# A change to a kernel

A Trainium2 kernel in raw Bass. Each change is traced through the code before it is run; then its result is given, and at the end why.

## The inputs

From the reference program:

~~~python
D_MODEL = 1024
BATCH = 1
SEQ = 128
DEPTH = 1
DEC_BATCH = 1
DEC_SEQ = 512
PAST_LEN = 256
GRID_W = 64
NA_HEADS = 8
HEAD_DIM = 64
NA_WIDTH = NA_HEADS * HEAD_DIM
WIN_ROWS = 8
WIN_COLS = 16
POOL_WINDOWS = (2, 4, 8, 16)
N_POOL_GROUPS = 4
POOL_GROUP_DIM = 128
POOL_WIDTH = N_POOL_GROUPS * POOL_GROUP_DIM
POOL_OUT_DIM = D_MODEL // N_POOL_GROUPS
N_EXPERTS = 16
CAPACITY_FACTOR = 2
D_EXPERT = 2752
N_MOD = 6
Q_BLOCK = 128
IN_WIDTH = 3 * NA_WIDTH + POOL_WIDTH + 2 * D_MODEL
EPS = 1e-6
NEG_INF = -1e30
kernel_name = "hybrid_na_pool_ecmoe_diffusion_step"
_drawn_inputs = setup_inputs
def setup_inputs(seed: int = 0) -> dict:
    key = jax.random.key(seed)
    ks = jax.random.split(key, 24)
    def nrm(k, shape, s):
        return jax.random.normal(k, shape, jnp.float32) * s
    return {
        'x_prompt': nrm(ks[0], (BATCH, SEQ, D_MODEL), 1.0),
        'x_sample': nrm(ks[1], (DEC_BATCH, DEC_SEQ, D_MODEL), 1.0),
        'cache_k': nrm(ks[2], (DEC_BATCH, DEPTH, PAST_LEN, NA_HEADS, HEAD_DIM), 1.0),
        'cache_v': nrm(ks[3], (DEC_BATCH, DEPTH, PAST_LEN, NA_HEADS, HEAD_DIM), 1.0),
        'c': nrm(ks[4], (DEC_BATCH, D_MODEL), 1.0),
        'c_ctx': nrm(ks[5], (D_MODEL,), 1.0),
        'norm1_g': 1.0 + nrm(ks[6], (DEPTH, D_MODEL), 0.02),
        'norm2_g': 1.0 + nrm(ks[7], (DEPTH, D_MODEL), 0.02),
        'w_ada': nrm(ks[8], (DEPTH, D_MODEL, N_MOD * D_MODEL), 0.5 * D_MODEL ** -0.5),
        'b_ada': nrm(ks[9], (DEPTH, N_MOD * D_MODEL), 0.02),
        'w_in': nrm(ks[10], (DEPTH, D_MODEL, IN_WIDTH), D_MODEL ** -0.5),
        'q_norm_g': 1.0 + nrm(ks[11], (DEPTH, HEAD_DIM), 0.02),
        'k_norm_g': 1.0 + nrm(ks[12], (DEPTH, HEAD_DIM), 0.02),
        'rpb': nrm(ks[13], (DEPTH, NA_HEADS, 2 * WIN_ROWS - 1, 2 * WIN_COLS - 1), 0.1),
        'w_att_proj': nrm(ks[14], (DEPTH, NA_WIDTH, D_MODEL), NA_WIDTH ** -0.5),
        'w_pool': nrm(ks[15], (DEPTH, N_POOL_GROUPS, POOL_GROUP_DIM, POOL_OUT_DIM), POOL_GROUP_DIM ** -0.5),
        'pool_scale': 1.0 + nrm(ks[16], (DEPTH, D_MODEL), 0.02),
        'w_out': nrm(ks[17], (DEPTH, D_MODEL, D_MODEL), D_MODEL ** -0.5),
        'w_router': nrm(ks[18], (DEPTH, D_MODEL, N_EXPERTS), D_MODEL ** -0.5),
        'w_gate_e': nrm(ks[19], (DEPTH, N_EXPERTS, D_MODEL, D_EXPERT), D_MODEL ** -0.5),
        'w_up_e': nrm(ks[20], (DEPTH, N_EXPERTS, D_MODEL, D_EXPERT), D_MODEL ** -0.5),
        'w_down_e': nrm(ks[21], (DEPTH, N_EXPERTS, D_EXPERT, D_MODEL), D_EXPERT ** -0.5),
    }
def setup_inputs(seed=0):
    import zlib
    import numpy as np
    out = dict(_drawn_inputs(seed))
    spreads = {}
    factors = {'cache_k': 5.817,
     'cache_v': 4.794,
     'norm1_g': 2.865,
     'norm2_g': 8.0,
     'q_norm_g': 8.0,
     'k_norm_g': 3.116,
     'rpb': 200.0,
     'pool_scale': 8.0}
    for name, (base, spread) in spreads.items():
        noise = np.random.default_rng([zlib.crc32(name.encode()), seed]).standard_normal(out[name].shape)
        drawn = base * np.exp(spread * noise) if base else spread * noise
        out[name] = __import__('jax').numpy.asarray(drawn.astype(out[name].dtype))
    for name, factor in factors.items():
        out[name] = (out[name] * factor).astype(out[name].dtype)
    return out
~~~

## The kernel

This version passes the check below. Parts that the changes do not touch are left out, as marked.

~~~python
from contextlib import ExitStack
import numpy as np
import concourse.bass as bass
from concourse import mybir
D = 1024
KD = D // 128
LAT, CTX = 512, 128
TOK = LAT + CTX
NT = TOK // 128
GRID_W, GRID_R = 64, 8
H, DH = 8, 64
PAST = 256
NE = 16
F = 2752
CAP_L, CAP_C = 2 * LAT // NE, 2 * CTX // NE
SLOTS = CAP_L + CAP_C
FC = 512
NCH = -(-F // FC)
NFB = -(-F // 128)
RING = 6
SLOT = KD * 512
PIECE = SLOT // 2
WBUF = 3
STREAM = 3
EPS = 1e-6
UNITS = 4 * H
WINDOW_BASE = (0, 8, 24, 32)
BIAS_VARIANT = (0, 1, 1, 2)
POOL_HALO = 8
ADA1 = [("ada", n) for n in range(4)]
QKV = [("in", 1), ("in", 0), ("in", 2)]
GATES = [("in", n) for n in range(3, 8)]
ADA2 = [("ada", n) for n in range(4, 12)]
TAIL = [("att", 0), ("out", 0), ("out", 1)]
CHUNKS = ADA1 + QKV + GATES + ADA2 + TAIL
C_QKV, C_GATES, C_ADA2, C_TAIL = 4, 7, 12, 20
USES = [len([i for i in range(len(CHUNKS)) if i % STREAM == s]) if s < STREAM else 0 for s in range(RING)]
def start(c):
    return 0 if c == 0 else F - (NCH - c) * FC
def width(c):
    return start(c + 1) - start(c) if c + 1 < NCH else FC
def fblocks(c):
    w = width(c)
    n = 128 if w % 128 == 0 else w // 2
    return [(f, n) for f in range(0, w, n)]
ORDER = [("gate", 0), ("up", 0)]
for _c in range(1, NCH):
    ORDER += [("gate", _c), ("up", _c), ("down", _c - 1)]
ORDER += [("down", NCH - 1)]
PIECES = []
for _j, (_kind, _c) in enumerate(ORDER):
    if _kind == "down":
        _n = len(fblocks(_c))
        PIECES += [(_j, _kind, _c, b, 2) for b in range(0, _n, 2)]
# ... lines 55 to 58 left out
NP = len(PIECES)
assert NP % WBUF == 0 and len(ORDER) % RING == 0
FIRST = {p[1:3]: min(i for i, q in enumerate(PIECES) if q[1:3] == p[1:3]) for p in PIECES}
LAST = {p[1:3]: max(i for i, q in enumerate(PIECES) if q[1:3] == p[1:3]) for p in PIECES}
SCALE_AT = 1
SCATTER_AT = 4
def step_kernel(nc, a, out):
    f32, f32r, u32 = mybir.dt.float32, mybir.dt.float32r, mybir.dt.uint32
    ALU = mybir.AluOpType
    ACT = mybir.ActivationFunctionType
    AX = mybir.AxisListType.X
# ... lines 70 to 80 left out
    NR = H * 15 * 31
    with ExitStack() as ctx:
        top = [-(-nc.sbuf_base // 64) * 64]
        def place(name, offset, shape, dt=f32):
            return nc.alloc_sbuf_tensor_at(name, shape, dt, offset=offset)
        def sb(name, shape, dt=f32):
            n = 4 * int(np.prod(shape[1:]))
            top[0] += -(-n // 32) * 32
            return place(name, top[0] - -(-n // 32) * 32, shape, dt)
        def sem(name):
            return ctx.enter_context(nc.semaphore(name))
        rpb_pad = nc.dram_tensor("rpb_pad", [1, NR + 32], f32, kind="Internal").ap()
        xn_rows = nc.dram_tensor("xn_rows", [TOK, D], f32, kind="Internal").ap()
# ... lines 94 to 115 left out
        x_rows = sb("x_rows", [SLOTS, D])
        xe_hi = sb("xe_hi", [128, KD, SLOTS], f32r)
        xe_lo = sb("xe_lo", [128, KD, SLOTS], f32r)
        hid = sb("hid", [SLOTS, 2, FC])
        hT_hi = sb("hT_hi", [128, 2, 4, SLOTS], f32r)
        hT_lo = sb("hT_lo", [128, 2, 4, SLOTS], f32r)
        y_f = sb("y_f", [128, D])
        y_hi = sb("y_hi", [SLOTS, D], f32r)
        y_lo = sb("y_lo", [SLOTS, D], f32r)
        back = sb("back", [SLOTS, TOK], f32r)
        iota = sb("iota", [SLOTS, TOK])
# ... lines 127 to 129 left out
        stream = [mixer[:, s * SLOT:(s + 1) * SLOT] for s in range(STREAM)]
        xe_f = y_f[:, 0:KD * SLOTS].rearrange("p (k s) -> p k s", s=SLOTS)
        def at(buf, start, *shape):
            n = 1
            for s in shape:
                n *= s
            v = buf[:, start:start + n]
            if len(shape) == 2:
                return v.rearrange("p (a b) -> p a b", b=shape[1])
            if len(shape) == 3:
                return v.rearrange("p (a b c) -> p a b c", b=shape[1], c=shape[2])
            return v
# ... lines 142 to 198 left out
        ps = ctx.enter_context(nc.psum_tensor("ps", [128, 8, 512], f32))
# ... lines 200 to 229 left out
        rows_saved = [sem("rows_saved0"), sem("rows_saved1")]
        gate2_ready, iota_loaded = sem("gate2_ready"), sem("iota_loaded")
        dve_step = sem("dve_step")
        hi_ready, lo_ready, pieces_used = sem("hi_ready"), sem("lo_ready"), sem("pieces_used")
        slots_refilled, gathers_begun = sem("slots_refilled"), sem("gathers_begun")
        place_ready, gathered, xe_turned = sem("place_ready"), sem("gathered"), sem("xe_turned")
        xe_scaled, xe_mod, xe_high, xe_ready = sem("xe_scaled"), sem("xe_mod"), sem("xe_high"), sem("xe_ready")
        silu_ready, h_done, h_turned = sem("silu_ready"), sem("h_done"), sem("h_turned")
        h_high, hT_ready = sem("h_high"), sem("hT_ready")
        y_scaled, y_high, y_ready = sem("y_scaled"), sem("y_high"), sem("y_ready")
        back_ready, scattered, added = sem("back_ready"), sem("scattered"), sem("added")
        block = ctx.enter_context(nc.Block())
        def chunk_read(i):
            if i < C_QKV:
                return mod_done, i + 1
            if i < C_GATES:
                return proj_done, NT * (i - C_QKV + 1)
            if i < C_ADA2:
                return gate_done, 4 * (i - C_GATES + 1)
            if i < C_TAIL:
                return mod_done, C_QKV + i - C_ADA2 + 1
            return (branches_done, KD) if i == C_TAIL else (out_done, NT)
        def chunk_slot(i):
            return stream[i % STREAM].rearrange("p (k n) -> p k n", n=512)
        def expert_dst(j):
            kind, c = ORDER[j]
            n = D if kind == "down" else width(c)
            blocks = len(fblocks(c)) if kind == "down" else KD
            return slots[j % RING][:, 0:blocks * n].rearrange("p (b n) -> p b n", n=n)
        def load_expert(eng, e, j, free_at=None):
            kind, c = ORDER[j]
            dst = expert_dst(j)
            if free_at is not None:
                eng.wait_ge(lo_ready, free_at)
                eng.sem_inc(slots_refilled, 1)
            if kind == "down":
                n = fblocks(c)[0][1]
                dst = dst[0:n]
                src = w_down[ds(e, 1), start(c):start(c) + width(c), :].rearrange("e (b p) n -> (e p) b n", p=n)
            else:
                w = w_gate if kind == "gate" else w_up
                src = w[ds(e, 1), :, :, start(c):start(c) + width(c)].rearrange("e p k f -> (e p) k f")
            eng.dma_start(dst, src).then_inc(slot_loaded[j % RING], 16)
        def arrived(e, j):
            return e * (16 * (len(ORDER) // RING)) + 16 * (USES[j % RING] + j // RING + 1)
        def piece_shape(p):
            j, kind, c, b0, nb = PIECES[p]
            return (fblocks(c)[0][1], nb * D) if kind == "down" else (128, nb * width(c))
        def piece(p):
            j, kind, c, b0, nb = PIECES[p]
            return expert_dst(j)[0:piece_shape(p)[0], b0:b0 + nb, :].rearrange("p b n -> p (b n)")
        def pieces_before(j):
            return len([p for p in PIECES if p[0] < j])
        @block.sync
        def _(sp):
            for r in range(GRID_R):
                sp.dma_start(x[r:128:GRID_R, 0:4, :], xs[r]).then_inc(x_loaded, 16)
            sp.dma_start(x[:, 4, :], a["x_prompt"][0]).then_inc(x_loaded, 16)
            for i, (kind, n) in enumerate(CHUNKS):
                if i >= STREAM:
                    sp.wait_ge(*chunk_read(i - STREAM))
                s = i % STREAM
                if kind == "att":
                    sp.dma_start(stream[s].rearrange("p (k n) -> p k n", n=D), w_att).then_inc(slot_loaded[s], 16)
                else:
                    w = {"ada": w_ada, "in": w_in, "out": w_out}[kind]
                    sp.dma_start(chunk_slot(i), w[:, :, n * 512:(n + 1) * 512]).then_inc(slot_loaded[s], 16)
                if i == 2:
                    sp.dma_start(k_past, a["cache_k"][0, 0].rearrange("(t p) h d -> p t (h d)", p=128)
                                 ).then_inc(past_loaded, 16)
                    sp.dma_start(v_past, a["cache_v"][0, 0].rearrange("(t p) h d -> p t (h d)", p=128)
                                 ).then_inc(past_loaded, 16)
                if i == C_QKV + 1:
                    sp.wait_ge(pad_written, 48)
                    for r in range(GRID_R):
                        for h in range(H):
                            src = bass.AP(rpb_pad.tensor, (h * 15 + 7 - r) * 31, [[1, 16], [31, GRID_R], [1, 48]])
                            sp.dma_start(rpb_wide[r:128:GRID_R, h], src).then_inc(wide_loaded, 16)
                if i == C_GATES + 1:
                    sp.wait_ge(bias_ready, 3)
                    sp.dma_start(w_pool, a["w_pool"][0].rearrange("g p n -> p g n")).then_inc(pool_loaded, 16)
            sp.wait_ge(gate_done, 20)
            sp.dma_start(w_router, a["w_router"][0].rearrange("(k p) n -> p k n", p=128)).then_inc(router_loaded, 16)
            sp.wait_ge(merged, KD)
            for j in (2, 3, 4, 5):
                load_expert(sp, 0, j)
            sp.wait_ge(out_done, NT)
            for j in (0, 1):
                load_expert(sp, 0, j)
            sp.wait_ge(best_ready, 1)
            sp.wait_ge(rows_saved[0], 16 * 3)
            sp.wait_ge(rows_saved[1], 16 * 2)
            sp.dma_start(iota[:, :], a["const_iota"]).then_inc(iota_loaded, 16)
            J = len(ORDER)
            with sp.Fori(0, NE - 1) as e:
                for j in range(RING, J + RING):
                    free_at = e * NP + pieces_before(j - RING + 1)
                    load_expert(sp, e + j // J, j % J, free_at)
            for j in range(RING, J):
                load_expert(sp, NE - 1, j, (NE - 1) * NP + pieces_before(j - RING + 1))
            sp.wait_ge(added, 1 + (NE + 1) * 2 * NT)
            for r in range(GRID_R):
                sp.dma_start(ys[r], x[r:128:GRID_R, 0:4, :]).then_inc(stored, 16)
            sp.dma_start(out["y_prompt"][0], x[:, 4, :]).then_inc(stored, 16)
            sp.wait_ge(stored, 16 * (GRID_R + 1 + 1))
            sp.wait_ge(kstate_stored, 16)
        @block.tensor
        def _(pe):
            mm, tr = nc.tensor.matmul, nc.tensor.transpose
            def chunk_arrived(i):
                pe.wait_ge(slot_loaded[i % STREAM], 16 * (i // STREAM + 1))
# ... lines 341 to 351 left out
            def modulation(i0, i1):
                for i in range(i0, i1):
                    chunk_arrived(i)
                    w = chunk_slot(i)
                    for b in range(4):
                        n = CHUNKS[i][1] * 4 + b
                        for k in range(KD):
                            last = mm(ps[:, 6, 2 * n:2 * n + 2], w[:, k, b * 128:(b + 1) * 128], condT[:, :, k],
                                      start=(k == 0), stop=(k == KD - 1))
                    last.then_inc(mod_done, 1)
# ... lines 362 to 400 left out
            NU = UNITS + 2
            for u in range(NU + 3):
# ... lines 403 to 427 left out
                if 2 <= u <= NU + 1:
                    m = u - 2
                    pe.wait_ge(probsT_ready, m + 1)
                    j = m // H
                    if m % H == 0 and j >= 2:
                        pe.wait_ge(att_scaled, j - 1)
                    if m < UNITS:
# ... lines 435 to 445 left out
                    last.then_inc(pv_done, 1)
                if u >= 3 and (u - 3) % H == H - 1 or u == NU + 2:
                    j = min((u - 3) // H, 4)
                    pe.wait_ge(att_scaled, j + 1)
# ... lines 450 to 535 left out
            def turn_gathered(e):
                pe.wait_ge(gathered, 16 * (e + 1))
                for d in range(KD):
                    last = tr(ps[:, d // 4 * 2, d % 4 * SLOTS:(d % 4 + 1) * SLOTS], x_rows[:, d * 128:(d + 1) * 128],
                              ident[0:SLOTS, 0:SLOTS])
                last.then_inc(xe_turned, 1)
            def turn_hidden(e, c):
                pe.wait_ge(h_done, e * NCH + c + 1)
                for b, (f, n) in enumerate(fblocks(c)):
                    last = tr(ps[0:n, 6, b * SLOTS:(b + 1) * SLOTS], hid[:, c % 2, f:f + n], ident[0:SLOTS, 0:SLOTS])
                last.then_inc(h_turned, 1)
            def scatter(e, i):
                pe.wait_ge(added, e * 2 * NT + i + 1)
                t, half = divmod(i, 2)
                for n, y in enumerate((y_hi, y_lo)):
                    last = mm(ps[:, 7, :], back[:, t * 128:(t + 1) * 128], y[:, half * 512:(half + 1) * 512],
                              start=(n == 0), stop=(n == 1))
                last.then_inc(scattered, 1)
            pe.wait_ge(gate2_ready, 1)
            turn_gathered(0)
            with pe.Fori(0, NE) as e:
                for p, (j, kind, c, b0, nb) in enumerate(PIECES):
                    hi, lo = w_hi[:, p % WBUF, :], w_lo[:, p % WBUF, :]
                    last_piece = p == LAST[kind, c]
                    if kind == "down":
                        if p == FIRST[kind, c]:
                            pe.wait_ge(hT_ready, e * NCH + c + 1)
                            if c == 0:
                                pe.wait_ge(y_scaled, e + 1)
                        kb = fblocks(c)[0][1]
                        first_of_all, last_of_all = c == 0 and b0 == 0, c == NCH - 1 and last_piece
                        pairs = [(hT_hi, hi), (hT_lo, hi)], [(hT_hi, lo)]
                        for part in range(2):
                            pe.wait_ge((hi_ready, lo_ready)[part], e * NP + p + 1)
                            for b in range(nb):
                                for half in range(2):
                                    for n, (h, w) in enumerate(pairs[part]):
                                        last = mm(ps[0:SLOTS, 4 + half, :], h[0:kb, c % 2, b0 + b, :],
                                                  w[0:kb, b * D + half * 512:b * D + (half + 1) * 512],
                                                  start=(first_of_all and part == 0 and b == 0 and n == 0),
                                                  stop=(last_of_all and part == 1 and b == nb - 1))
                    else:
                        bank, w0 = c % 2 + (2 if kind == "up" else 0), width(c)
                        if p == FIRST[kind, c]:
                            if c < 2:
                                pe.wait_ge(xe_ready, e + 1)
                            else:
                                pe.wait_ge(h_done, e * NCH + c - 1)
                        pairs = [(xe_hi, hi), (xe_lo, hi)], [(xe_hi, lo)]
                        for part in range(2):
                            pe.wait_ge((hi_ready, lo_ready)[part], e * NP + p + 1)
                            for b in range(nb):
                                for n, (h, w) in enumerate(pairs[part]):
                                    last = mm(ps[0:SLOTS, bank, 0:w0], h[:, b0 + b, :], w[:, b * w0:(b + 1) * w0],
                                              start=(b0 + b == 0 and part == 0 and n == 0),
                                              stop=(last_piece and part == 1 and b == nb - 1))
                    last.then_inc(pieces_used, 1)
                    if 0 <= p - SCATTER_AT < 2 * NT:
                        if p == SCATTER_AT:
                            pe.wait_ge(y_ready, e + 1)
                            pe.wait_ge(back_ready, e + 1)
                        scatter(e, p - SCATTER_AT)
                    if kind == "gate" and c >= 1 and last_piece:
                        turn_hidden(e, c - 1)
                    if (kind, c) == ("up", NCH - 1) and last_piece:
                        turn_gathered(e + 1)
                    if (kind, c) == ("down", NCH - 2) and last_piece:
                        turn_hidden(e, NCH - 1)
            pe.wait_ge(y_ready, NE + 1)
            pe.wait_ge(back_ready, NE + 1)
            for i in range(2 * NT):
                scatter(NE, i)
        @block.scalar
        def _(act):
            A = nc.scalar.activation
            pieces = [("c", 0), ("c_ctx", 8), ("norm1_g", 16), ("norm2_g", 24), ("pool_scale", 32), ("b_ada", 40)]
            for name, r in pieces:
                src = a[name] if name == "c_ctx" else a[name][0]
                act.dma_start(rows[r:r + src.shape[0] // 128, :], src.rearrange("(k p) -> k p", p=128)
                              ).then_inc(rows_loaded, 16)
            for i, name in enumerate(("q_norm_g", "k_norm_g")):
                for half in range(2):
                    act.dma_start(rows[88 + i:89 + i, half * DH:(half + 1) * DH], a[name]).then_inc(rows_loaded, 16)
            act.dma_start(keep[:, :], a["const_keep"]).then_inc(consts_loaded, 16)
            act.dma_start(misc[:, 4096:4544], a["const_mixer"]).then_inc(consts_loaded, 16)
            act.dma_start(kg_row, a["k_norm_g"].broadcast_to([128, DH])).then_inc(consts_loaded, 16)
            act.dma_start(rpb_pad[:, 16:16 + NR], rpb_flat).then_inc(pad_written, 16)
            act.dma_start(rpb_pad[:, 0:16], rpb_flat[:, 0:16]).then_inc(pad_written, 16)
            act.dma_start(rpb_pad[:, 16 + NR:32 + NR], rpb_flat[:, NR - 16:NR]).then_inc(pad_written, 16)
            act.wait_ge(x_loaded, 16 * (GRID_R + 1))
            for t in range(NT):
                A(xn[t % 2], x[:, t, :], ACT.Square, accum_out=ss1[:, t:t + 1]).then_inc(squared1, 1)
                act.wait_ge(squared1, t + 1)
            act.wait_ge(ms1_ready, 1)
            A(rs1, ss1, ACT.Sqrt).then_inc(root1, 1)
            act.wait_ge(vec_ready, 1)
            A(sigT, vecT[:, 0:2 * KD], ACT.Sigmoid).then_inc(cond_sig, 1)
            for t in range(NT):
                act.wait_ge(x_turned, t + 1)
                b = 2 * (t % 3)
                A(hT[:, :, t * 128:(t + 1) * 128].rearrange("p (a k) n -> p a k n", a=2),
                  ps[:, b:b + 2, :].rearrange("p a (k n) -> p a k n", n=128), ACT.Copy).then_inc(h_copied, 1)
            for t in range(2):
                act.wait_ge(past_turned, t + 1)
                A(kT[:, :, TOK + t * 128:TOK + (t + 1) * 128],
                  ps[:, 7 * t, :].rearrange("p (k n) -> p k n", n=128), ACT.Copy).then_inc(past_ready, 1)
            def turned_out(m):
                act.wait_ge(qk_turned, m + 1)
                dst = (kT, qT)[m // NT][:, :, m % NT * 128:(m % NT + 1) * 128]
                A(dst, ps[:, 4 + m % 2, :].rearrange("p (k n) -> p k n", n=128), ACT.Copy,
                  scale=gT[:, 0, 1 - m // NT:2 - m // NT]).then_inc(qkT_ready, 1)
            for i in range(3 * NT):
                act.wait_ge(proj_done, i + 1)
                if i < 2 * NT:
                    if i >= 2:
                        act.wait_ge(qk_ms, i - 1)
                    A(squares[i % 2], ps[:, i % 4, :], ACT.Square).then_inc(qk_squared, 1)
                    act.wait_ge(qk_ms, i + 1)
                    A(rs_qk[i % 2], ss_qk[i % 2], ACT.Sqrt).then_inc(qk_root, 1)
                else:
                    A(v_tok[:, i - 2 * NT, :], ps[:, i % 4, :], ACT.Copy).then_inc(v_copied, 1)
                if 1 <= i <= 2 * NT:
# ... lines 658 to 664 left out
            NU = UNITS + 2
# ... lines 666 to 692 left out
                      lat.rearrange("p (c r) -> p r c", r=GRID_R), ACT.Copy).then_inc(gate_copied, 1)
                    A(u_ctx[:, i, POOL_HALO:POOL_HALO + CTX], con, ACT.Copy).then_inc(gate_copied, 1)
                else:
                    g = (gaT if i < 12 else gbT)[:, (i - 4) % KD, :]
                    A(g[:, 0:LAT], lat, ACT.Sigmoid).then_inc(gate_copied, 1)
                    A(g[:, LAT:TOK], con, ACT.Sigmoid).then_inc(gate_copied, 1)
            for i in range(4):
                act.wait_ge(row_done, i + 1)
                A(gate1_row[:, i // 2, i % 2 * 512:(i % 2 + 1) * 512], ps[:, 7, :], ACT.Copy).then_inc(row_copied, 1)
            for t in range(NT):
                act.wait_ge(x2_ready, t + 1)
                A(square_junk, x[:, t, :], ACT.Square, accum_out=ss2[:, t:t + 1]).then_inc(squared2, 1)
                act.wait_ge(ms2_ready, t + 1)
                A(rs2[:, t:t + 1], ss2[:, t:t + 1], ACT.Sqrt).then_inc(root2, 1)
                act.wait_ge(xn2_ready, t + 1)
                act.dma_start(xn_rows[t * 128:(t + 1) * 128, :], xn2[t % 2]
                              ).then_inc(rows_saved[t % 2], 16)
            act.wait_ge(max2_ready, 1)
            A(aff, aff, ACT.Exp).then_inc(exp2_ready, 1)
            def high_columns(e):
                act.wait_ge(xe_mod, e + 1)
                A(xe_hi[:, :, :], xe_f, ACT.Copy).then_inc(xe_high, 1)
            def silu(e, c):
                act.wait_ge(pieces_used, WBUF + e * NP + LAST["gate", c] + 1)
                if c < 2:
                    act.wait_ge(h_turned, e * NCH + NCH)
                else:
                    act.wait_ge(h_turned, e * NCH + NCH + c - 1)
                A(hid[:, c % 2, 0:width(c)], ps[0:SLOTS, c % 2, 0:width(c)], ACT.Silu).then_inc(silu_ready, 1)
            def high_hidden(e, c):
                act.wait_ge(h_turned, e * NCH + NCH + c + 1)
                kb, nb = fblocks(c)[0][1], len(fblocks(c))
                A(hT_hi[0:kb, c % 2, 0:nb, :], ps[0:kb, 6, 0:nb * SLOTS].rearrange("p (b s) -> p b s", s=SLOTS),
                  ACT.Copy).then_inc(h_high, 1)
            def high_rows(e):
                act.wait_ge(y_scaled, e + 1)
                act.wait_ge(scattered, 2 * NT * (e + 1))
                A(y_hi[:, :], y_f[0:SLOTS, :], ACT.Copy).then_inc(y_high, 1)
            high_columns(0)
            with act.Fori(0, NE) as e:
                for p, (j, kind, c, b0, nb) in enumerate(PIECES):
                    if p == FIRST[kind, c]:
                        act.wait_ge(slot_loaded[j % RING], arrived(e, j))
                    act.wait_ge(pieces_used, e * NP + p + 1)
                    rows_, n = piece_shape(p)
                    A(w_hi[0:rows_, p % WBUF, 0:n], piece(p), ACT.Copy).then_inc(hi_ready, 1)
                    for cc in range(NCH):
                        if p == min(LAST["gate", cc] + 1, NP - 1):
                            silu(e, cc)
                        if cc < NCH - 1 and p == LAST["up", cc + 1]:
                            high_hidden(e, cc)
                    if p == SCALE_AT + 1:
                        high_rows(e)
                    if p == FIRST["down", NCH - 2] + 1:
                        high_columns(e + 1)
                high_hidden(e, NCH - 1)
            high_rows(NE)
        @block.vector
        def _(dve):
            V = nc.vector
            steps = [0]
            def then(ins):
                steps[0] += 1
                ins.then_inc(dve_step, 1)
                dve.wait_ge(dve_step, steps[0])
            dve.wait_ge(squared1, NT)
            V.tensor_scalar(ss1, ss1, 1.0 / D, EPS, ALU.mult, ALU.add).then_inc(ms1_ready, 1)
            dve.wait_ge(root1, 1)
            then(V.reciprocal(rs1, rs1))
            for t in range(NT):
                if t >= 2:
                    dve.wait_ge(x_turned, t - 1)
                V.tensor_scalar(xn[t % 2], x[:, t, :], rs1[:, t:t + 1], None, ALU.mult).then_inc(x_normed, 1)
                if t == 0:
                    dve.wait_ge(vec_done, 1)
                    V.tensor_copy(vecT[:, :], ps[:, 7, 0:90]).then_inc(vec_ready, 1)
                    dve.wait_ge(vec_ready, 1)
                    V.tensor_scalar(gT[:, 0, 0:1], vecT[:, 88:89], DH ** -0.5, None, ALU.mult)
                    V.tensor_copy(gT[:, 0, 1:2], vecT[:, 89:90])
                if t == 1:
                    dve.wait_ge(cond_sig, 1)
                    V.tensor_tensor(condT.rearrange("p a k -> p (a k)"), sigT, vecT[:, 0:2 * KD], ALU.mult
                                    ).then_inc(cond_ready, 1)
            b_ada = vecT[:, 40:88]
            dve.wait_ge(mod_done, C_QKV)
            then(V.tensor_tensor(modT[:, 0:16, :], ps[:, 6, 0:32].rearrange("p (n c) -> p n c", c=2),
                                 b_ada[:, 0:16].unsqueeze(2).broadcast_to([128, 16, 2]), ALU.add))
            then(V.scalar_tensor_tensor(scale1[:, :, :], modT[:, 8:16, :], 1.0,
                                        vecT[:, 16:24].unsqueeze(2).broadcast_to([128, 8, 2]), ALU.add, ALU.mult))
            dve.wait_ge(h_copied, NT)
            for k in range(KD):
                V.tensor_scalar(hT[:, k, 0:LAT], hT[:, k, 0:LAT], scale1[:, k, 0:1], modT[:, k, 0:1], ALU.mult, ALU.add)
                V.tensor_scalar(hT[:, k, LAT:TOK], hT[:, k, LAT:TOK], scale1[:, k, 1:2], modT[:, k, 1:2],
                                ALU.mult, ALU.add).then_inc(h_ready, 1)
            for i in range(2 * NT):
                dve.wait_ge(qk_squared, i + 1)
                then(V.tensor_reduce(ss_qk[i % 2], squares[i % 2].rearrange("p (h d) -> p h d", d=DH), AX, ALU.add))
                V.tensor_scalar(ss_qk[i % 2], ss_qk[i % 2], 1.0 / DH, EPS, ALU.mult, ALU.add).then_inc(qk_ms, 1)
                dve.wait_ge(qk_root, i + 1)
                then(V.reciprocal(rs_qk[i % 2], rs_qk[i % 2]))
                if i >= 2:
                    dve.wait_ge(qk_turned, i - 1)
                V.tensor_tensor(normed[i % 2].rearrange("p (h d) -> p h d", d=DH),
                                ps[:, i % 4, :].rearrange("p (h d) -> p h d", d=DH),
                                rs_qk[i % 2].unsqueeze(2).broadcast_to([128, H, DH]), ALU.mult).then_inc(qk_normed, 1)
                if i == NT - 1:
                    dve.wait_ge(qk_normed, NT)
                    V.tensor_tensor(k_state, normed[i % 2].rearrange("p (h d) -> p h d", d=DH),
                                    kg_row.unsqueeze(1).broadcast_to([128, H, DH]), ALU.mult).then_inc(kstate_ready, 1)
            NU = UNITS + 2
            dve.wait_ge(bias_ready, 3)
            def finish_tile(j):
                dve.wait_ge(pv_done, min(H * (j + 1), NU))
                sums = expsum[:, j * H:(j + 1) * H]
                then(V.reciprocal(inv_sum, sums))
                if j == 0:
                    dve.wait_ge(kstate_stored, 16)
                if j >= 2:
                    dve.wait_ge(att_turned, j - 1)
                V.tensor_tensor(att[j % 2].rearrange("p (h d) -> p h d", d=DH),
                                ps[:, 5 + j % 2, :].rearrange("p (h d) -> p h d", d=DH),
                                inv_sum.unsqueeze(2).broadcast_to([128, H, DH]), ALU.mult).then_inc(att_scaled, 1)
            def copy_turned(j):
                dve.wait_ge(att_turned, j + 1)
                V.tensor_copy(attT[:, :, j * 128:(j + 1) * 128],
                              ps[:, 7, :].rearrange("p (k n) -> p k n", n=128)).then_inc(attT_ready, 1)
            for u in range(NU):
# ... lines 820 to 826 left out
                else:
                    V.tensor_reduce(negmax_c[:, u - UNITS:H:2], s.rearrange("p (h n) -> p h n", n=128), AX, ALU.max,
                                    negate=True).then_inc(max_ready, 1)
                if u >= 10 and u % H == 2 and u < NU - 1:
                    finish_tile(u // H - 1)
                if u >= 12 and u % H == 5:
                    copy_turned(u // H - 1)
            finish_tile(3)
# ... lines 835 to 839 left out
            for g in range(4):
                dve.wait_ge(gate_copied, 2 * (g + 1))
                for u_set, L, order in ((u_lat, LAT, True), (u_ctx, CTX, False)):
# ... lines 843 to 858 left out
                    else:
                        dst, fi, ui = pooledT[:, g, LAT:TOK], f[:, c:c + L], u[:, c:c + L]
                    V.scalar_tensor_tensor(dst, fi, 1.0 / (2 << g), ui, ALU.mult, ALU.subtract).then_inc(pooled_ready, 1)
                    dve.wait_ge(pooled_ready, 2 * g + (1 if order else 2))
            dve.wait_ge(mod_done, C_QKV + len(ADA2))
# ... lines 864 to 908 left out
            then(V.tensor_reduce(rmax, logits, AX, ALU.max))
            V.tensor_tensor(aff, logits, rmax.unsqueeze(2).broadcast_to([128, NT, NE]), ALU.subtract
                            ).then_inc(max2_ready, 1)
            dve.wait_ge(exp2_ready, 1)
# ... lines 913 to 917 left out
            V.tensor_copy(affN[:, 0:LAT].rearrange("p (r c) -> p r c", c=GRID_W),
                          ps[0:NE, 7, :].rearrange("p (c r) -> p r c", r=GRID_R))
            then(V.tensor_copy(affN[:, LAT:TOK], ps[0:NE, 4, 0:CTX]))
            for o, m, s0, cap in ((0, LAT, 0, CAP_L), (LAT, CTX, CAP_L, CAP_C)):
                src, dst = affN[:, o:o + m], left[:, o:o + m]
                for n in range(s0, s0 + cap, 8):
                    then(V.max(best[:, n:n + 8], src))
                    V.max_index(found[:, n:n + 8], best[:, n:n + 8], src)
                    then(V.match_replace(dst, best[:, n:n + 8], src, -1.0))
                    src = dst
            lat = found[:, 0:CAP_L]
            then(V.tensor_scalar(found_col[:, 0:CAP_L], lat, GRID_W - 1, 3, ALU.bitwise_and, ALU.logical_shift_left))
            then(V.tensor_scalar(lat, lat, 6, None, ALU.logical_shift_right))
            then(V.tensor_tensor(lat, lat, found_col[:, 0:CAP_L], ALU.bitwise_or))
            then(V.tensor_copy(best_place, found))
            V.tensor_scalar(best_place[:, CAP_L:SLOTS], best_place[:, CAP_L:SLOTS], float(LAT), None, ALU.add
                            ).then_inc(best_ready, 1)
            for i in range(4):
                if i:
                    dve.wait_ge(row_done, 4 + i)
                cols = modT[:, 40 + i // 2 * 4:44 + i // 2 * 4, i % 2:i % 2 + 1]
                V.tensor_tensor(diag, ident.unsqueeze(1).broadcast_to([128, 4, 128]),
                                cols.broadcast_to([128, 4, 128]), ALU.mult).then_inc(diag_ready, 1)
                if i == 0:
                    dve.wait_ge(best_turned, 1)
                    V.memset(gates[:, 0:1], 0.0)
                    V.memset(places[:, NE:NE + 2], 0.0)
                    V.tensor_copy(gates[:, 1:NE + 1], ps[0:SLOTS, 5, 0:NE])
                    then(V.tensor_copy(places[:, 0:NE], ps[0:SLOTS, 5, NE:2 * NE]))
                    then(V.tensor_copy(places_int[:, :], places[:, :]))
                    V.tensor_copy(place_now[:, :], places_int[:, 0:1]).then_inc(place_ready, 1)
            dve.wait_ge(row_done, 8)
            dve.wait_ge(rows_saved[0], 16 * 3)
            dve.wait_ge(rows_saved[1], 16 * 2)
            V.tensor_copy(gate2_row[:, :].rearrange("p (a n) -> p a n", a=2), ps[0:SLOTS, 0:2, :]
                          ).then_inc(gate2_ready, 1)
            V.memset(ps[0:SLOTS, 4:6, :], 0.0).then_inc(pieces_used, WBUF)
            V.memset(back[:, :].bitcast(f32), 0.0).then_inc(back_ready, 1)
            dve.sem_inc(scattered, 2 * NT)
            dve.sem_inc(added, 1)
            dve.sem_inc(h_turned, NCH)
            def fit_columns(e):
                dve.wait_ge(xe_turned, e + 1)
                X = ps[:, 0:3:2, 0:4 * SLOTS].rearrange("p a (k s) -> p a k s", s=SLOTS)
                xe4 = xe_f.rearrange("p (a k) s -> p a k s", a=2)
                for s, (o, m) in enumerate(((0, CAP_L), (CAP_L, CAP_C))):
                    last = V.tensor_tensor(xe4[:, :, :, o:o + m], X[:, :, :, o:o + m],
                                           scale2[:, :, s:s + 1].rearrange("p (a k) o -> p a k o", a=2)
                                           .broadcast_to([128, 2, 4, m]), ALU.mult)
                last.then_inc(xe_scaled, 1)
                dve.wait_ge(xe_scaled, e + 1)
                for s, (o, m) in enumerate(((0, CAP_L), (CAP_L, CAP_C))):
                    last = V.tensor_tensor(xe_f[:, :, o:o + m], xe_f[:, :, o:o + m],
                                           modT[:, 24:32, s:s + 1].broadcast_to([128, 8, m]), ALU.add)
                last.then_inc(xe_mod, 1)
            def low_columns(e):
                dve.wait_ge(xe_high, e + 1)
                V.tensor_tensor(xe_lo[:, :, :], xe_f, xe_hi[:, :, :].bitcast(f32), ALU.subtract).then_inc(xe_ready, 1)
            def hidden(e, c):
                dve.wait_ge(pieces_used, WBUF + e * NP + LAST["up", c] + 1)
                dve.wait_ge(silu_ready, e * NCH + c + 1)
                h = hid[:, c % 2, 0:width(c)]
                V.tensor_tensor(h, h, ps[0:SLOTS, 2 + c % 2, 0:width(c)], ALU.mult).then_inc(h_done, 1)
            def low_hidden(e, c):
                dve.wait_ge(h_high, e * NCH + c + 1)
                kb, nb = fblocks(c)[0][1], len(fblocks(c))
                V.tensor_tensor(hT_lo[0:kb, c % 2, 0:nb, :],
                                ps[0:kb, 6, 0:nb * SLOTS].rearrange("p (b s) -> p b s", s=SLOTS),
                                hT_hi[0:kb, c % 2, 0:nb, :].bitcast(f32), ALU.subtract).then_inc(hT_ready, 1)
            def scale_rows(e):
                dve.wait_ge(pieces_used, WBUF + e * NP)
                dve.wait_ge(xe_ready, e + 1)
                V.scalar_tensor_tensor(y_f[0:SLOTS, :].rearrange("p (a n) -> p a n", a=2), ps[0:SLOTS, 4:6, :],
                                       gates[:, ds(e, 1)], gate2_row[:, :].rearrange("p (a n) -> p a n", a=2),
                                       ALU.mult, ALU.mult).then_inc(y_scaled, 1)
            def low_rows(e):
                dve.wait_ge(y_high, e + 1)
                V.tensor_tensor(y_lo[:, :], y_f[0:SLOTS, :], y_hi[:, :].bitcast(f32), ALU.subtract
                                ).then_inc(y_ready, 1)
            def add_back(e, i):
                dve.wait_ge(scattered, 2 * NT + e * 2 * NT + i + 1)
                t, half = divmod(i, 2)
                xt = x[:, t, half * 512:(half + 1) * 512]
                V.tensor_tensor(xt, xt, ps[:, 7, :], ALU.add).then_inc(added, 1)
            fit_columns(0)
            low_columns(0)
            dve.wait_ge(gathered, 16)
            V.tensor_copy(place_now[:, :], places_int[:, 1:2]).then_inc(place_ready, 1)
            dve.wait_ge(iota_loaded, 16)
            with dve.Fori(0, NE) as e:
                for p, (j, kind, c, b0, nb) in enumerate(PIECES):
                    rows_, n = piece_shape(p)
                    dve.wait_ge(hi_ready, e * NP + p + 1)
                    V.tensor_tensor(w_lo[0:rows_, p % WBUF, 0:n], piece(p), w_hi[0:rows_, p % WBUF, 0:n].bitcast(f32),
                                    ALU.subtract).then_inc(lo_ready, 1)
                    if p == SCALE_AT:
                        scale_rows(e)
                    if p == SCALE_AT + 1:
                        low_rows(e)
                    if 0 <= p - SCATTER_AT - 1 < 2 * NT:
                        add_back(e, p - SCATTER_AT - 1)
                    for cc in range(NCH):
                        if p == LAST["up", cc] + 1:
                            hidden(e, cc)
                        if cc < NCH - 1 and p == LAST["up", cc + 1]:
                            low_hidden(e, cc)
                    if p == SCATTER_AT + 2 * NT + 2:
                        V.tensor_scalar(back[:, :], iota[:, :], places[:, ds(e, 1)], None, ALU.is_equal
                                        ).then_inc(back_ready, 1)
                        dve.wait_ge(gathered, 16 * (e + 2))
                        V.tensor_copy(place_now[:, :], places_int[:, ds(e + 2, 1)]).then_inc(place_ready, 1)
                    if p == FIRST["down", NCH - 2]:
                        fit_columns(e + 1)
                    if p == FIRST["down", NCH - 2] + 1:
                        low_columns(e + 1)
                low_hidden(e, NCH - 1)
            scale_rows(NE)
            low_rows(NE)
            for i in range(2 * NT):
                add_back(NE, i)
        @block.gpsimd
        def _(pool):
            pool.wait_ge(wide_loaded, 16 * GRID_R * H)
            pool.wait_ge(consts_loaded, 48)
            for v in range(3):
                for h in range(H):
                    last = nc.gpsimd.tensor_tensor(
                        bias[:, v * H + h], rpb_wide[:, h, :, 8 * v:32 + 8 * v][:, :, ::-1].rearrange("p r c -> p c r"),
                        mask[:, v, :].unsqueeze(2).broadcast_to([128, 32, GRID_R]), ALU.add)
                last.then_inc(bias_ready, 1)
            pool.wait_ge(rows_saved[0], 16 * 3)
            pool.wait_ge(rows_saved[1], 16 * 2)
            def gather(e):
                pool.wait_ge(place_ready, e + 1)
                pool.sem_inc(gathers_begun, 1)
                nc.gpsimd.indirect_dma_start(
                    out=x_rows[:, :], out_offset=None, in_=xn_rows,
                    in_offset=bass.IndirectOffsetOnAxis(ap=place_now[:, 0:1], axis=0)).then_inc(gathered, 16)
            gather(0)
            with pool.Fori(0, NE) as e:
                pool.wait_ge(xe_turned, e + 1)
                gather(e + 1)
def _constants():
    keep = np.eye(128, dtype=np.float32)
    mixer = np.zeros((128, 448), np.float32)
    for v, (j, base) in enumerate(((0, 0), (1, 8), (3, 32))):
        qc = 16 * j + np.arange(128)[:, None] // 8
        kc = base + np.arange(32)[None, :]
        start = np.clip(qc - 8, 0, 48)
        mixer[:, v * 32:(v + 1) * 32] = np.where((kc >= start) & (kc < start + 16), 0.0, -1e30)
    fix = np.ones((4, 2, 8), np.float64)
    for g in range(4):
        w = 2 << g
        for i in range(8):
            fix[g, 0, i] = w / (i + w - w // 2 - max(i - w // 2, 0))
            fix[g, 1, i] = w / (min(i - 8 + w - w // 2, 0) - (i - 8 - w // 2))
    mixer[:, 96:160] = fix.reshape(1, 64)
    mixer[:, 160:288] = 1.0
    mixer[:, 288:288 + CAP_L] = 1.0
    mixer[:, 288 + SLOTS + CAP_L:288 + 2 * SLOTS] = 1.0
    iota = np.tile(np.arange(TOK, dtype=np.float32), (SLOTS, 1))
    return {"const_keep": keep, "const_mixer": mixer, "const_iota": iota}
_OUTS = {"y_prompt": (1, CTX, D), "y_sample": (1, LAT, D), "state_k": (CTX, H * DH), "state_v": (CTX, H * DH)}
def kernel(**inputs):
    import concourse.bacc as bacc
    from concourse.bass_utils import run_bass_kernel_spmd
    nc = bacc.Bacc("TRN2", target_bir_lowering=False, num_devices=1)
    arrays, a, out = {}, {}, {}
    inputs = {**inputs, "rpb": np.asarray(inputs["rpb"])[..., ::-1]}
    for name, v in {**inputs, **_constants()}.items():
        v = np.ascontiguousarray(v)
        arrays[f"in_{name}"] = v
        a[name] = nc.dram_tensor(f"in_{name}", v.shape, mybir.dt.from_np(v.dtype), kind="ExternalInput").ap()
    for name, shape in _OUTS.items():
        out[name] = nc.dram_tensor(f"out_{name}", shape, mybir.dt.float32, kind="ExternalOutput").ap()
    step_kernel(nc, a, out)
    r = run_bass_kernel_spmd(nc, [arrays], core_ids=[0]).results[0]
    state = (1, 1, CTX, H, DH)
    return (r["out_y_prompt"], r["out_y_sample"], r["out_state_k"].reshape(state), r["out_state_v"].reshape(state))
~~~

## The check

Each version is built for the chip and then run in the instruction-level simulator with its race detector on. The run must end, and the outputs must be finite and agree with the reference within bounds. A version can fail by a data race, a semaphore race, a deadlock, NaN or inf, wrong values, a read of memory that it has not written, or a refusal by the build. The simulator fills memory that was never written with NaN and refuses most reads of bytes that still belong to an earlier tile. The race detector takes semaphore waits and drains, with what follows from them, as order. Queue order serves between TensorE's matmuls and transposes, except in the row-tile case below; on another engine it does not order a compute instruction's write after an earlier compute instruction's read, whatever the distance. It also counts as data races, when nothing orders them, two engines on one PSUM bank and 32-partition quadrant, reads included; two matmuls from different row tiles of one tiling mode into one bank and quadrant; and two Pool instructions in which different Q7 cores both read or both write the same 16 partitions, the cores being counted from each operand's start partition. A wait on an engine's compute instruction covers its earlier compute instructions. Most reads of SBUF or PSUM bytes last written under another tensor's name are refused, padding included.

## Change 1, to the kernel above

~~~diff
--- before.py
+++ after.py
@@ -599,7 +599,7 @@
                         turn_hidden(e, c - 1)
                     if (kind, c) == ("up", NCH - 1) and last_piece:
                         turn_gathered(e + 1)
-                    if (kind, c) == ("down", NCH - 2) and last_piece:
+                    if p == FIRST["down", NCH - 2]:
                         turn_hidden(e, NCH - 1)
             pe.wait_ge(y_ready, NE + 1)
             pe.wait_ge(back_ready, NE + 1)
@@ -745,7 +745,8 @@
                         high_rows(e)
                     if p == FIRST["down", NCH - 2] + 1:
                         high_columns(e + 1)
-                high_hidden(e, NCH - 1)
+                    if p == FIRST["down", NCH - 1]:
+                        high_hidden(e, NCH - 1)
             high_rows(NE)
         @block.vector
         def _(dve):
@@ -970,9 +971,6 @@
                     last = V.tensor_tensor(xe_f[:, :, o:o + m], xe_f[:, :, o:o + m],
                                            modT[:, 24:32, s:s + 1].broadcast_to([128, 8, m]), ALU.add)
                 last.then_inc(xe_mod, 1)
-            def low_columns(e):
-                dve.wait_ge(xe_high, e + 1)
-                V.tensor_tensor(xe_lo[:, :, :], xe_f, xe_hi[:, :, :].bitcast(f32), ALU.subtract).then_inc(xe_ready, 1)
             def hidden(e, c):
                 dve.wait_ge(pieces_used, WBUF + e * NP + LAST["up", c] + 1)
                 dve.wait_ge(silu_ready, e * NCH + c + 1)
@@ -990,20 +988,15 @@
                 V.scalar_tensor_tensor(y_f[0:SLOTS, :].rearrange("p (a n) -> p a n", a=2), ps[0:SLOTS, 4:6, :],
                                        gates[:, ds(e, 1)], gate2_row[:, :].rearrange("p (a n) -> p a n", a=2),
                                        ALU.mult, ALU.mult).then_inc(y_scaled, 1)
-            def low_rows(e):
-                dve.wait_ge(y_high, e + 1)
-                V.tensor_tensor(y_lo[:, :], y_f[0:SLOTS, :], y_hi[:, :].bitcast(f32), ALU.subtract
-                                ).then_inc(y_ready, 1)
             def add_back(e, i):
                 dve.wait_ge(scattered, 2 * NT + e * 2 * NT + i + 1)
                 t, half = divmod(i, 2)
                 xt = x[:, t, half * 512:(half + 1) * 512]
                 V.tensor_tensor(xt, xt, ps[:, 7, :], ALU.add).then_inc(added, 1)
             fit_columns(0)
-            low_columns(0)
+            dve.wait_ge(iota_loaded, 16)
             dve.wait_ge(gathered, 16)
             V.tensor_copy(place_now[:, :], places_int[:, 1:2]).then_inc(place_ready, 1)
-            dve.wait_ge(iota_loaded, 16)
             with dve.Fori(0, NE) as e:
                 for p, (j, kind, c, b0, nb) in enumerate(PIECES):
                     rows_, n = piece_shape(p)
@@ -1012,8 +1005,6 @@
                                     ALU.subtract).then_inc(lo_ready, 1)
                     if p == SCALE_AT:
                         scale_rows(e)
-                    if p == SCALE_AT + 1:
-                        low_rows(e)
                     if 0 <= p - SCATTER_AT - 1 < 2 * NT:
                         add_back(e, p - SCATTER_AT - 1)
                     for cc in range(NCH):
@@ -1028,11 +1019,9 @@
                         V.tensor_copy(place_now[:, :], places_int[:, ds(e + 2, 1)]).then_inc(place_ready, 1)
                     if p == FIRST["down", NCH - 2]:
                         fit_columns(e + 1)
-                    if p == FIRST["down", NCH - 2] + 1:
-                        low_columns(e + 1)
-                low_hidden(e, NCH - 1)
+                    if p == FIRST["down", NCH - 1]:
+                        low_hidden(e, NCH - 1)
             scale_rows(NE)
-            low_rows(NE)
             for i in range(2 * NT):
                 add_back(NE, i)
         @block.gpsimd
@@ -1045,6 +1034,7 @@
                         bias[:, v * H + h], rpb_wide[:, h, :, 8 * v:32 + 8 * v][:, :, ::-1].rearrange("p r c -> p c r"),
                         mask[:, v, :].unsqueeze(2).broadcast_to([128, 32, GRID_R]), ALU.add)
                 last.then_inc(bias_ready, 1)
+            G = nc.gpsimd
             pool.wait_ge(rows_saved[0], 16 * 3)
             pool.wait_ge(rows_saved[1], 16 * 2)
             def gather(e):
@@ -1053,10 +1043,20 @@
                 nc.gpsimd.indirect_dma_start(
                     out=x_rows[:, :], out_offset=None, in_=xn_rows,
                     in_offset=bass.IndirectOffsetOnAxis(ap=place_now[:, 0:1], axis=0)).then_inc(gathered, 16)
+            def low_columns(e):
+                pool.wait_ge(xe_high, e + 1)
+                G.tensor_tensor(xe_lo[:, :, :], xe_f, xe_hi[:, :, :].bitcast(f32), ALU.subtract).then_inc(xe_ready, 1)
+            def low_rows(e):
+                pool.wait_ge(y_high, e + 1)
+                G.tensor_tensor(y_lo[:, :], y_f[0:SLOTS, :], y_hi[:, :].bitcast(f32), ALU.subtract
+                                ).then_inc(y_ready, 1)
             gather(0)
             with pool.Fori(0, NE) as e:
                 pool.wait_ge(xe_turned, e + 1)
                 gather(e + 1)
+                low_columns(e)
+                low_rows(e)
+            low_rows(NE)
 def _constants():
     keep = np.eye(128, dtype=np.float32)
     mixer = np.zeros((128, 448), np.float32)
~~~

### Trace

1. The diff, hunk by hunk.
 - PE: `turn_hidden(e, NCH - 1)` moves from the last to the first piece of down NCH-2 (PSUM bank 6, `hid`, `h_done`, `h_turned`).
 - ACT: `high_hidden(e, NCH - 1)` moves from the loop tail to the first piece of down NCH-1 (`hT_hi`, bank 6, `h_high`).
 - DVE: the `low_columns` and `low_rows` definitions go, along with calls `low_columns(0)`, `low_rows(e)`, `low_columns(e + 1)` and `low_rows(NE)`.
 - DVE: the `iota_loaded` wait moves ahead of the `gathered` wait.
 - DVE: `low_hidden(e, NCH - 1)` moves to the first piece of down NCH-1 (`hT_lo`, `hT_ready`).
 - Pool: `G`, `low_columns` and `low_rows` are defined. The loop gains `low_columns(e)` and `low_rows(e)`, and the tail gains `low_rows(NE)` (`xe_lo`, `y_lo`, `y_f`, `xe_ready`, `y_ready`).

2. Chunk numbers. NCH = ceil(2752/512) = 6; width(0) = 192 and the rest are 512. `ORDER` ends gate 5, up 5, down 4, down 5. Down 4 and down 5 have four blocks each, so two pieces each. With q = `FIRST["down", 4]`, down 4 is q and q+1, and down 5 is q+2 and q+3. How gate and up are cut into pieces is in the omitted lines, but `FIRST` and `LAST` are enough here.

3. PE hunk. Can `turn_hidden(e, 5)` at q overwrite bank 6 while chunk 4 is still being read from it? At q, PE has already waited on `pe.wait_ge(hT_ready, e * NCH + c + 1)` with c = 4. That increment comes from `low_hidden(e, 4)`, which itself waits on `h_high` from ACT's copy. Both readers of bank 6 are therefore finished. Closed by that wait.

4. Can the moved turn deadlock? It waits for `h_done` 6e+6. DVE runs `hidden(e, 5)` when `p == LAST["up", cc] + 1`, that is at q, after issuing the low part of piece q. PE's matmuls for q need only that low part, so they finish. `hidden` needs up 5's last piece used and `silu(e, 5)`, which ACT issues after gate 5. No edge returns to PE's turn. Closed.

5. ACT and DVE moves to q+2. PE's first down 5 piece waits for `hT_ready` 6e+6. ACT at q+2 waits for `pieces_used` e*NP+q+3, which with the initial WBUF = 3 credit means PE has finished piece q-1; `h_turned` follows piece q. ACT then copies, DVE subtracts, and PE proceeds. The half `c % 2` = 1 was last read by down 3, which PE issued before the turn. The wait on `h_turned` covers those reads. Closed.

6. Iota wait. SP loads `iota` after `rows_saved` and `best_ready`, with no dependency on `place_ready` 2. Moving the wait a few lines earlier closes no cycle.

7. Pool operand legality. Both new instructions are elementwise with SBUF operands only: `xe_f` is a view of `y_f`, and the others are `xe_hi`, `xe_lo`, `y_hi` and `y_lo`. The Trainium skill's GPSIMD page bars Pool from PSUM, and none is touched. Partitions start at 0 for each operand (128 for columns, 80 for rows), so core k always serves the same sixteen partitions. No pair of different Q7 cores reads or writes the same sixteen.

8. Does Pool's reading of `y_f` race with DVE's next write?
 - `scale_rows(e)` overwrites `xe_f` after `dve.wait_ge(xe_ready, e + 1)`, which Pool now increments.
 - `fit_columns(e+1)` overwrites `y_f` after `xe_turned` e+2. PE increments that after up 5, later in its stream than its own wait for `y_ready` e+1 at piece 4. Pool's `low_rows(e)` read is thus ordered.
 - The writes Pool needs arrive through `xe_high` and `y_high`, whose ACT instructions waited on `xe_mod` and `y_scaled`.
 All close.

9. Does Pool's write race with PE's reads? `xe_lo` for e+1 follows `xe_high` e+2, which follows `xe_turned`, issued after PE's last up piece. `y_lo` for e+1 follows `y_high`, and `high_rows` waits for `scattered`, so the previous scatters are covered. Closed.

10. Pool order, e = 0. Pool: `gather(0)`, wait `xe_turned` 1, `gather(1)` needing `place_ready` 2 (set before DVE's loop), `low_columns(0)` giving `xe_ready` 1, `low_rows(0)` giving `y_ready` 1. DVE's `scale_rows(0)` at piece 1 gets `xe_ready` 1. No cycle in the first trip.

11. Middle trip, e = 7. `gather(8)` needs `place_ready` 9. DVE supplies two before the loop and one per trip, so trip 6 reaches 9. `low_columns(7)` needs `xe_high` 8, given in ACT's trip 6. `xe_ready` then reaches 8, as `scale_rows(7)` asks.

12. Last trip and tail. Does the new range of `low_columns` cover the same indices?
 - Before: `low_columns(0)` plus `low_columns(e + 1)` for e = 0..15 gave indices 0..16, so `xe_ready` ended at 17.
 - After: `low_columns(e)` for e = 0..15 gives indices 0..15, so `xe_ready` ends at 16.
 - The range is exclusive: SP's `Fori(0, NE - 1)` is followed by a separate `NE - 1`, and `added` counts (NE + 1)*2*NT.
 - The Pool tail has `low_rows(NE)` but no `low_columns(NE)`.

13. Who needs the 17th? `scale_rows(NE)` after DVE's loop runs `dve.wait_ge(xe_ready, e + 1)` with e = 16, so it asks for 17. In the printed code `low_columns` is the only incrementer, and its work belongs to the expert phase, past the omitted stretches. DVE stops there. `y_scaled` stays at 16, `high_rows(16)` on ACT waits for 17, Pool's `low_rows(16)` waits for `y_high` 17, PE waits for `y_ready` 17, and SP waits for the final `added`. Nothing can release any of them.

14. Remaining place: `low_rows` runs indices 0..15 in the loop plus 16 in the tail, matching `y_ready` NE + 1. Only the column side is one short.

15. Forecast. The new cross-engine accesses are ordered by the waits in steps 3 to 9, so no race is found to come first. The short count on `xe_ready`, 16 against 17, holds on every schedule and stops the kernel after the sixteenth expert, before the last rows are scaled and stored. The run is expected to hang.

Verdict before the run: it deadlocks (chance of passing: 3 in 100).

### Result

The version deadlocked.

~~~text
DeadlockException: Deadlock detected!
simulate(): machine quiescent with 17 timeline(s) still parked — deadlock:
  core 0 I-2940: parked on SemWait { wait: SyncWait { sync_type: semaphore, id: 199, ant_name: Some("y_ready"), wait_mode: sem_ge_imm, wait_value: Some(17), wait_reg: None }, receive_overhead_ns: 12 }
  core 0 I-3644: parked on SemWait { wait: SyncWait { sync_type: semaphore, id: 197, ant_name: Some("y_scaled"), wait_mode: sem_ge_imm, wait_value: Some(17), wait_reg: None }, receive_overhead_ns: 4 }
  core 0 I-404: parked on SemWait { wait: SyncWait { sync_type: semaphore, id: 202, ant_name: Some("added"), wait_mode: sem_ge_imm, wait_value: Some(171), wait_reg: None }, receive_overhead_ns: 0 }
  core 0 I-4560: parked on SemWait { wait: SyncWait { sync_type: semaphore, id: 191, ant_name: Some("xe_ready"), wait_mode: sem_ge_imm, wait_value: Some(17), wait_reg: None }, receive_overhead_ns: 7 }
[cut]
~~~

## Trying a fix

Steps 12 and 13 found it: I-4560, `scale_rows(NE)`, is parked on `xe_ready` 17, while Pool's loop stops at 16. The `y_scaled`, `y_ready` and `added` waits follow; the rest is cut. Pool must run `low_columns(NE)` before `low_rows(NE)`, which itself depends on it.

~~~diff
--- before.py
+++ after.py
@@ -1057,4 +1057,5 @@
                 low_columns(e)
                 low_rows(e)
+            low_columns(NE)
             low_rows(NE)
 def _constants():
~~~

ACT's sixteenth trip already brings `xe_high` to 17, so Pool's new call can run and `xe_ready` reaches 17. DVE then scales, ACT copies, and Pool's `low_rows(NE)` releases PE. The added write of `xe_lo` follows PE's last up piece through `xe_turned`, and DVE's overwrite of `y_f` waits for the added read. What remains is a race in the moved work that the hang hid; the printed waits order it, so passing is likely. Chance of passing: 88 in 100.

The patched version passed the check.

The pass confirms that the missing call was what stopped the kernel, and that the changed version with it ends, race-free and within bounds, in the simulator; the patched version was not run on a chip. The race that the try named as remaining did not appear. The patch cures the fault and gives up no part of the change. Another place, not run, would be `low_columns(0)` before Pool's loop with `low_columns(e + 1)` after `low_rows(e)`. The moved turns and copies were not tested alone.

## Why change 1 failed

The rule comes from the code: a `wait_ge` above the highest count that the semaphore reaches never opens. Before the change `low_columns(0)` ahead of DVE's loop and `low_columns(e + 1)` inside it gave `xe_ready` its seventeen increments. A chip would hang too (not run); the Trainium skill's page on hangs names unsatisfiable semaphore waits as a cause.

The trace in hindsight. Steps 12 and 13 decided it: the count of increments before and after the change, and the wait that asks for one more. The four parked waits shown agree with step 13's chain; Pool's wait for `y_high` is not among them. Step 13 set the left-out stretches aside by the phase they belong to; the parked wait bears this out. The pass of the patched version shows, for the simulator only, no race and no hang in what steps 3 to 11 looked at: the earlier bank 6 turn, the moved `high_hidden` and `low_hidden`, the moved `iota_loaded` wait, and Pool's use of `y_f`, `xe_lo` and `y_lo`, among others.

To carry over. When calls that increment a semaphore are moved or re-indexed around a loop, on the same engine or another (here one call before the loop plus `e + 1` inside became `e`), count that semaphore's increments over prologue, loop and tail against the largest value any wait asks for.
